# A change to a kernel

A Trainium2 kernel in raw Bass. Each change is traced through the code before it is run; then its result is given, and at the end why.

## The inputs

From the reference program:

~~~python
D_MODEL = 1024
BATCH = 1
SEQ = 256
DEPTH = 2
N_A_LAYERS = DEPTH // 2
N_B_LAYERS = DEPTH - N_A_LAYERS
D_FF = 2816
CONV_WIDTH = 3
N_HEADS = 16
N_KV_GROUPS = 4
HEADS_PER_GROUP = N_HEADS // N_KV_GROUPS
HEAD_DIM = D_MODEL // N_HEADS
N_BRANCH = 3
CMP_BLOCK = 32
CMP_STRIDE = 16
CMP_HIDDEN = 2 * HEAD_DIM
SLC_BLOCK = 64
N_SELECT = 16
WINDOW = 512
Q_BLOCK = 128
N_BUCKETS = 32
MAX_EXACT = N_BUCKETS // 2
MAX_DISTANCE = 4096
EPS = 1e-6
NEG = -1e30
BIG = 1e30
QBLK = 128
NORM_EPS = 1e-6
ROPE_BASE = 10000.0
MAX_POS_OFFSET = 4096
A_HEADS = 8
A_HEAD_DIM = 64
IDX_HEADS = 4
IDX_DIM = 64
DSA_TOPK = 256
A_WIDTH = A_HEADS * A_HEAD_DIM
B_HEADS = 4
B_QK_DIM = 64
B_V_DIM = 128
RET_CHUNK = 128
B_WIDTH = B_HEADS * B_V_DIM
C_HEADS = 4
C_QK_DIM = 64
C_V_DIM = 128
C_WIDTH = C_HEADS * C_V_DIM
D_HEADS = 8
D_NOPE_DIM = 64
D_ROPE_DIM = 32
D_V_DIM = 64
D_Q_LORA = 256
D_KV_LORA = 128
D_WIDTH = D_HEADS * D_V_DIM
EVEN_MIX_WIDTH = A_WIDTH + B_WIDTH
EVEN_IN = sum(EVEN_WIDTHS)
def setup_inputs(seed=0):
    out = dict(first_inputs(seed))
    for name, value in second_inputs(seed + 1).items():
        if name != "x":
            out[name + "_2"] = value
    return out
def setup_inputs(seed=0):
    import zlib
    import numpy as np
    out = dict(_drawn_inputs(seed))
    spreads = {}
    factors = {'ffn2_norm': 3.116,
     'attn_q_norm': 7.746,
     'kv_norm': 5.181,
     'k_norm': 7.448,
     'cmp_pe_k': 4.583,
     'post_norm_2': 3.446,
     'diff_subln_2': 6.727,
     'mla_q_norm_2': 8.0,
     'mla_kv_norm_2': 8.0}
    for name, (base, spread) in spreads.items():
        noise = np.random.default_rng([zlib.crc32(name.encode()), seed]).standard_normal(out[name].shape)
        drawn = base * np.exp(spread * noise) if base else spread * noise
        out[name] = __import__('jax').numpy.asarray(drawn.astype(out[name].dtype))
    for name, factor in factors.items():
        out[name] = (out[name] * factor).astype(out[name].dtype)
    return out
~~~

## The kernel

This version passes the check below. Parts that the changes do not touch are left out, as marked.

~~~python
from contextlib import ExitStack
import numpy as np
import concourse.bass as bass
from concourse import mybir
F32 = mybir.dt.float32
F32R = mybir.dt.float32r
BF16 = mybir.dt.bfloat16
I32 = mybir.dt.int32
ALU = mybir.AluOpType
ACT = mybir.ActivationFunctionType
AX = mybir.AxisListType.X
P = 128
T = 256
D = 1024
KT = D // P
# ... lines 16 to 26 left out
SQRT_D = 0.125
# ... lines 28 to 31 left out
C_ID, C_ONE, C_BLK, C_PB, C_PD, C_M, C_DEC, C_FRB, C_FRD, C_PM = (
    0, 128, 256, 384, 512, 640, 1024, 1024 + 4 * 384, 1025 + 4 * 384, 1026 + 4 * 384)
C_W = C_PM + 1
EW = 511
BW = 383
G_FFN1_0, G_FFN1_1, G_MIX_0, G_MIX_1, G_FFN2_0, G_FFN2_1, G_PRE_0, G_PRE_1, G_POST_0, G_POST_1, G_KV = range(11)
def shape_constants():
# ... lines 39 to 43 left out
    for m in range(P):
        lo = m % 64 < 32
        c[m + 32 if lo else m - 32, C_PB + m] = -1.0 if lo else 1.0
    for m in range(64, 96):
        lo = m < 80
# ... lines 49 to 74 left out
def build(nc, a, out):
    ctx = ExitStack()
    with ctx:
        def sb(name, shape, dt=F32):
            return ctx.enter_context(nc.sbuf_tensor(name, shape, dt))
        sems = {}
        def S(name):
            if name not in sems:
                sems[name] = ctx.enter_context(nc.semaphore(name))
            return sems[name]
        raw_a = sb("raw_a", [P, 2, KT, T])
        raw_b = sb("raw_b", [P, 2, D])
        wah, wal = sb("wah", [P, 2, KT, T], F32R), sb("wal", [P, 2, KT, T], F32R)
        wbh, wbl = sb("wbh", [P, 2, D], F32R), sb("wbl", [P, 2, D], F32R)
        hres = sb("hres", [P, KT, T])
        sqs = sb("sqs", [P, 512])
        cst = sb("cst", [P, C_W])
# ... lines 92 to 96 left out
        vecs = arena[:, 11].rearrange("p (a b) -> p a b", a=2)
        par = sb("par", [P, 160])
        gains = par[:, 0:88].rearrange("p (g t) -> p g t", t=KT)
        convw = par[:, 88:112].rearrange("p (w t) -> p w t", t=KT)
        gsub, gmq, gmk, gq, gk = par[:, 112:113], par[:, 113:115], par[:, 115:116], par[:, 116:117], par[:, 117:120]
        pe_kv = par[:, 128:160].rearrange("p (v j) -> p v j", v=2)
# ... lines 103 to 108 left out
        angles, turn = (arena[:, 8], arena[:, 12]), arena[:, 9]
        rope = sb("rope", [P, 4, T])
        eps = sb("eps", [P, 1])
        lut = sb("lut", [P, 1])
        rt = sb("rt", [P, 512])
        rstd = sb("rstd", [P, 512])
        tmp = sb("tmp", [P, 2, 512])
# ... lines 116 to 122 stand in the diff
        pbuf = sb("pbuf", [P, 6, 384])
        ptb = sb("ptb", [P, 4, 384])
        nmx = sb("nmx", [P, 2 * ND, 2])
        sm = sb("sm", [P, 2 * ND, 2])
        rs = sb("rs", [P, 2 * ND, 2])
        gates = sb("gates", [P, 2, 48])
        widx = sb("widx", [P, 2, 4])
        iwT = tmp[64:68, 1, 0:T]
        hcmp = sb("hcmp", [P, 2, 60])
        kcT = sb("kcT", [P, 60])
        vc = sb("vc", [NC, T])
# ... lines 134 to 139 stand in the diff
        def two_banks(i, rows, w):
            return psum[0:rows, 512 * i:512 * (i + 2)].rearrange("p (b c) -> p b c", b=2)[:, :, 0:w]
        fscr = nc.dram_tensor("bias_rows", (P, 16, BW), F32, kind="Internal").ap()
        def acc(o):
            return bank[o // 2][:, (o % 2) * T:(o % 2 + 1) * T]
        ident = cst[:, C_ID:C_ID + P]
        blk1 = cst[:, C_BLK:C_BLK + P]
        one1 = cst[:, C_ONE:C_ONE + P]
        causal = cst[:, C_M:C_M + 384]
# ... lines 149 to 155 left out
        blk = arena[:, 28:36].rearrange("p a c -> p (a c)")[:, 0:1920].rearrange("p (v j c) -> p v j c", v=2, j=16)
        frow = t384[:, :, :, :].rearrange("p a b c -> p (a b c)")
        sqm = arena[:, 36:44]
# ... lines 159 to 178 left out
        MIX = {"nsa": [qT[:, i] for i in range(8)],
# ... lines 180 to 183 left out
        w1s = (pbuf[:, :, :].rearrange("p a c -> p (a c)")[:, 0:16 * P].rearrange("p (j c) -> p j c", c=P),
# ... lines 185 to 262 left out
        for half in range(2):
# ... lines 264 to 281 left out
        def _(sp):
# ... lines 283 to 330 left out
            def load_a(dst, src):
                wa.wait_free(sp)
                s = wa.slot()
                sp.dma_start(dst(s), src).then_inc(wa.loaded[s], 16)
# ... lines 335 to 351 left out
            for tt in range(2):
                sp.dma_start(xn[:, tt, :], a["x"][0, tt * P:(tt + 1) * P, :]).then_inc(S("x_loaded"), 16)
# ... lines 354 to 394 left out
            for j in range(4):
                half, tt = j // 2, j % 2
# ... lines 397 to 401 left out
                sp.dma_start(out[0, tt * P:(tt + 1) * P, c], xn[:, tt, c]).then_inc(S("y_stored"), 16)
# ... lines 403 to 406 left out
        def fm(chunk, dst, silu_=False):
            return dict(chunk=chunk, kind="F", parts=[("F", 0, lambda w: w[:, 0:P], P), ("F", T, lambda w: w[:, P:T], P)],
                        moves=[(dst, whole, slice(0, P))],
                        silu=dst.rearrange("p t c -> p (t c)") if silu_ else None)
        def nat(chunk, col, n, dst, func=ACT.Copy):
# ... lines 412 to 454 left out
        def nsa_duos():
            duos = []
            for pair in range(8):
# ... lines 458 to 462 left out
                duos.append(dict(kind="cmp", q=q, k=[kcT[r, g * NC:(g + 1) * NC] for r in rows],
                                 bias=tcmp[:, :].rearrange("p (i n h) -> p h i n", i=2, h=16)[:, 2 * pair:2 * pair + 2],
                                 scale=SQRT_D, v=[vc[:, g * 64:(g + 1) * 64]] * 2, rows=rows, coef=gate[0],
                                 first=True, last=False, **tile))
                for br in range(2):
                    src = [kT if (g % 2) == half else kS for half in range(2)]
                    duos.append(dict(kind="full", q=q, k=[src[i][rows[i], 2 * br + g // 2] for i in range(2)],
                                     bias=t384[:, pair % 2, :, :], scale=SQRT_D,
# ... lines 471 to 473 left out
        def even_duos():
            duos = []
            rows = [slice(0, 64), slice(64, P)]
            for pair in range(4):
                duos.append(dict(kind="full", q=[eq[r, pair] for r in rows], k=[ek[r, pair] for r in rows],
                                 bias=dmask[:, None, :].to_broadcast([P, 2, 384]), scale=SQRT_D,
# ... lines 480 to 482 left out
        def odd_duos():
            duos = []
            bias = causal[:, None, :].to_broadcast([P, 2, 384])
            rows = [slice(0, 64), slice(64, P)]
            for h in range(4):
                v = [cv[:, t, h * P:(h + 1) * P] for t in range(2)]
                duos.append(dict(kind="full", q=[cq[r, h] for r in rows], k=[ck[r, h] for r in rows], bias=bias,
                                 scale=SQRT_D, v=[v, v], rows=[slice(0, P)] * 2, coef="lambda", first=True, last=True,
                                 tile=h, unit=h, gate=None))
            for pair in range(4):
                hs = (2 * pair, 2 * pair + 1)
                duos.append(dict(kind="full", q=[q96[0:96, h] for h in hs], k=[k96[0:96, h] for h in hs], bias=bias,
                                 scale=96 ** -0.5, v=[[mv[:, t, h * 64:(h + 1) * 64] for t in range(2)] for h in hs],
                                 rows=rows, coef=None, first=True, last=True, tile=4 + pair, unit=4 + pair,
                                 gate=dg[:, pair]))
# ... lines 498 to 511 left out
        def _(pe):
            wb = Ring("b")
            n = dict(half=0, rn=0, sq=0, sqn=0, pj=0, ffn=0, hid=0, sa=0, ps=0, res=4)
            mm = nc.tensor.matmul
            pe.sem_inc(wb.free, 2)
            def sum_squares(nacc, w, mat, src=None, dst=None):
                src = sqs[:, :] if src is None else src
                dst = bank[6] if dst is None else dst
                n["sq"] += 1
                pe.wait_ge(S("sq_ready"), n["sq"])
                if dst is bank[6]:
                    pe.wait_ge(S("rt_ready"), n["rn"])
                for t in range(nacc):
                    m = mm(dst[:, 0:w], mat, src[:, t * w:(t + 1) * w], start=t == 0, stop=t == nacc - 1)
                m.then_inc(S("ss_ready"), 1)
                n["rn"] += 1
            n["hn"] = 0
            def sum_residual():
                pe.wait_ge(S("rt_ready"), n["rn"])
                for j in range(4):
                    n["half"] += 1
                    pe.wait_ge(S("half_ready"), n["half"])
                    m = mm(bank[6][:, 0:T], one1, sqm[:, 2 * j, :], start=j == 0, stop=j == 3)
# ... lines 535 to 547 stand in the diff
                n["sqn"] += 4
            def wait_hn(k):
                if k % 2 == 0:
                    pe.wait_ge(S("hn_ready"), n["hn"] - 3 + k // 2)
            def mm3(dst, wh, wl, xh, xl, start, stop):
                mm(dst, wh, xh, start=start, stop=False)
                mm(dst, wh, xl, start=False, stop=False)
                return mm(dst, wl, xh, start=False, stop=stop)
            def open_bank(b):
                mm(bank[b][:, :], zero[:, 0:P], zero[:, :], start=True, stop=False)
            def close_bank(b):
                return mm(bank[b][:, :], zero[:, 0:P], zero[:, :], start=False, stop=True)
            def open_acc():
                for b in range(4):
                    mm(bank[b][:, :], zero[:, 0:P], zero[:, :], start=True, stop=False)
            def add_rows(i, u, xh, xl, chunks, tiles=None):
# ... lines 564 to 567 left out
                for o in range(KT):
                    c = slice(o * P, (o + 1) * P)
                    m = mm3(acc(o), th[:, c], tl[:, c], xh, xl, False,
                            last and o % 2 == 1 and o < KT - 1)
                    if o == KT - 1:
                        m.then_inc(wb.free, 1)
                        if last:
                            mm(acc(o), zero[:, 0:P], zero[:, 0:T], start=False, stop=True
                               ).then_inc(S("acc_ready"), 1)
                    elif last and o % 2:
                        m.then_inc(S("acc_ready"), 1)
            def ffn(sums=True, extra=lambda: None, halves=False):
                n["hn"] += 4
                def up(i, u):
# ... lines 582 to 607 stand in the diff
                    hs = (n["hid"] + u) % 2
# ... lines 609 to 615 stand in the diff
                    if not sums:
                        pe.wait_ge(S("gs_ready"), n["ffn"] + 3)
                staged(pe, FC, up, down, after_first)
                n["res"] += 4
                for k in ("ffn", "hid", "sa"):
                    n[k] += FC
                wb.advance(FC)
            def conv():
                n["hn"] += 4
                def gates_in(i, u):
                    pe.wait_ge(S("conv_ready"), u + 1 + 2 * i)
                    b = 4 + 2 * (u % 2)
                    if i is FIRST and u == 0:
                        s = n["sa"] % 2
                        pe.wait_ge(S("a_lo"), n["sa"] + 1)
                        for k in range(KT):
                            wait_hn(k)
                            if k == 0:
                                open_bank(b)
                            for g in range(2):
                                c = slice(g * P, (g + 1) * P)
                                mm3(bank[b][:, g * T:(g + 1) * T], wah[:, s, k, c], wal[:, s, k, c],
                                    hnh[:, k, :], hnl[:, k, :], False, False)
                        close_bank(b).then_inc(S("bc_ready"), 1)
                    for g, dst in enumerate((bank[b][:, 0:T], bank[b][:, T:2 * T], bank[b + 1][:, 0:T])):
                        if i is FIRST and u == 0 and g < 2:
                            continue
                        if g == 2 and u == 1:
                            pe.wait_ge(S("rt_ready"), n["rn"])
                        if g != 1:
                            pe.wait_ge(S("a_lo"), n["sa"] + 2 * u + g // 2 + 1 + 4 * i)
                        s, c = (n["sa"] + g // 2) % 2, slice(g % 2 * P, g % 2 * P + P)
                        for k in range(KT):
                            m = mm3(dst, wah[:, s, k, c], wal[:, s, k, c], hnh[:, k, :], hnl[:, k, :],
# ... lines 650 to 653 left out
                def down(i, u):
                    pe.wait_ge(S("conv_ready"), u + 3 + 2 * i)
                    hs = (n["hid"] + u) % 2
# ... lines 657 to 666 left out
            def project(name, between=lambda chunk: None):
                jobs = JOBS[name]
                n["hn"] += 4
                for idx, job in enumerate(jobs):
                    chunk = job["chunk"]
                    pe.wait_ge(S("a_lo"), n["sa"] + chunk + 1)
# ... lines 673 to 677 left out
                    if idx == 0:
# ... lines 679 to 685 left out
                        close_bank(at_b).then_inc(S("pj_ready"), 1)
# ... lines 687 to 705 left out
            def mix_out(name):
                pe.wait_ge(S("rt_ready"), n["rn"])
# ... lines 708 to 715 left out
            def attend(name, between=lambda st: None):
                duos = STAGES[name]
                M, d0, u0_ = len(duos), DBASE[name], UBASE[name]
                for st in range(M + LAG + 1):
# ... lines 720 to 756 left out
                    if st >= LAG + 1:
                        j = st - LAG - 1
                        g, du = d0 + j, duos[j]
                        gu = u0_ + du["unit"]
# ... lines 761 to 763 left out
                        if first and gu >= 2:
                            pe.wait_ge(S("o_evac"), gu - 1)
                        rows = du["rows"]
                        if du["kind"] == "cmp":
                            for i in range(2):
                                x = mm(o[rows[i], 0:T], v_[i], pt[i][0:NC, 0:T], start=first, stop=last)
                        elif du["coef"] == "lambda":
                            mm(o[:, 0:T], v_[0][0], pt[0][:, 0:T], start=True, stop=False)
                            x = mm(o[:, P:T], v_[0][1], pt[0][:, T:384], start=False, stop=True)
                        else:
                            for i in range(2):
                                mm(o[rows[i], 0:T], v_[i][0], pt[i][:, 0:T], start=first, stop=False)
                            for i in range(2):
                                x = mm(o[rows[i], P:T], v_[i][1], pt[i][:, T:384], start=False, stop=last)
# ... lines 778 to 780 left out
            pe.transpose(bank[6][:, 0:16], vecs[0:16, 0, :], cst[0:16, C_ID:C_ID + 16]).then_inc(S("par_turned"), 1)
            pe.wait_ge(S("x_loaded"), 32)
            for j in range(4):
                for t in range(2):
                    for tt in range(2):
                        x = pe.transpose(bank[j][:, t * T + tt * P:t * T + (tt + 1) * P],
                                         xn[:, tt, (2 * j + t) * P:(2 * j + t + 1) * P], ident)
# ... lines 788 to 790 left out
            mm(bank[7][0:16, 0:EW], rb[:, :], onehot[:, 0:EW], start=True, stop=True).then_inc(S("rows_ready"), 1)
            mm(bank[5][0:16, 0:EW], rb[:, :], onehot[:, EW:2 * EW], start=True, stop=True).then_inc(S("rows_ready"), 1)
            pe.wait_ge(S("par_ready"), 1)
            pe.wait_ge(S("turned_rows_copied"), 1)
            for i in range(2):
                for b in range(NC):
                    at = EW + 224 + P * i - 16 * b
                    x = pe.transpose(bank[6][:, (i * NC + b) * 16:(i * NC + b + 1) * 16], frow[0:16, at:at + P],
                                     cst[0:16, C_ID:C_ID + 16])
            x.then_inc(S("bias_ready"), 1)
            pe.wait_ge(S("zero_ready"), 1)
            pe.wait_ge(S("bias_copied"), 1)
# ... lines 803 to 809 stand in the diff
            ffn(extra=rest_of_parameters, halves=True)
            conv()
            ffn()
            def kv_between(c):
                if c in (3, 5):
                    sum_squares(1, 512, blk1)
            project("kv", kv_between)
# ... lines 817 to 829 stand in the diff
                    for g in range(4):
                        x = mm(bank[1][0:NC, g * 64:(g + 1) * 64], hcmp[:, 1, g * NC:(g + 1) * NC], w2v[:, :],
                               start=True, stop=True)
                    x.then_inc(S("kc_ready"), 1)
                else:
                    sum_squares(1, 60 if c == 1 else 512, blk1)
# ... lines 836 to 838 left out
            def nsa_between(st):
                if st == 1:
                    sum_squares(1, 512, blk1)
                elif st == 3:
                    pe.wait_ge(S("rt_ready"), n["rn"])
# ... lines 844 to 848 left out
            def index_scores(heads):
                for h in heads:
                    r = slice(64 * (h % 2), 64 * (h % 2) + 64)
                    if h >= 2:
                        pe.wait_ge(S("relu_ready"), h - 1)
                    for tt in range(2):
                        x = mm(bank[h % 2][:, tt * T:(tt + 1) * T], iq[r, h // 2, tt * P:(tt + 1) * P], ik[r, :],
                               start=True, stop=True)
                    x.then_inc(S("idx_ready"), 1)
            def retention_scores(heads):
                for h in heads:
                    r = slice(64 * (h % 2), 64 * (h % 2) + 64)
# ... lines 861 to 864 left out
                    mm(b[:, 0:T], k[:, 0:P], q, start=True, stop=True)
                    mm(b[:, T:384], k[:, P:T], q[:, P:T], start=True, stop=True).then_inc(S("ret_s"), 1)
# ... lines 867 to 876 left out
            def even_between(c):
# ... lines 878 to 883 left out
                elif c == 4:
                    wait_scaled(pe, PJ["q"] + 4)
                    pe.wait_ge(S("rt_ready"), n["rn"])
# ... lines 887 to 896 left out
                elif c == 7:
                    wait_finished(pe, PJ["q"] + 6)
                    pe.wait_ge(S("rt_ready"), n["rn"])
# ... lines 900 to 917 left out
            def odd_between(c):
# ... lines 919 to 935 left out
                elif c == 6:
                    pe.wait_ge(S("rt_ready"), n["rn"])
# ... lines 938 to 964 left out
            for j in range(4):
                half, tt = j // 2, j % 2
                if Y_BANK[j] == 6:
                    pe.wait_ge(S("rt_ready"), n["rn"])
# ... lines 969 to 972 left out
            for half in range(2):
                for t in range(4):
                    pe.wait_ge(S("y_part"), 4 * half + t + 1)
# ... lines 976 to 982 left out
        def _(act):
# ... lines 984 to 987 left out
            act.dma_start(cst[:, 0:C_BLK], a["consts"][:, 0:C_BLK]).then_inc(S("const_loaded"), 16)
            for dst, src in PARAMS[:NGAIN]:
                act.dma_start(dst, src).then_inc(S("gains_loaded"), 16)
            def hi_a(parts=1, w=T, i=0, u=0):
                wa.wait_loaded(act, i, u, parts)
                s = (n["sa"] + u) % 2
                act.activation(wah[:, s, :, 0:w], raw_a[:, wa.slot(u), :, 0:w], ACT.Copy).then_inc(S("a_hi"), 1)
            def hi_b(i=0, u=0):
# ... lines 996 to 998 left out
                act.activation(wbh[:, s], raw_b[:, s], ACT.Copy).then_inc(S("b_hi"), 1)
            def hi_row(c):
# ... lines 1001 to 1008 left out
                act.activation(row_tile(wbh, wah, c), row_tile(raw_b, raw_a, c), ACT.Copy).then_inc(S("b_hi"), 1)
# ... lines 1010 to 1024 left out
            def squares(srcs, dst=None):
                dst = sqs[:, :] if dst is None else dst
                at = 0
                act.wait_ge(S("ss_ready"), n["rn"])
# ... lines 1029 to 1032 left out
            def take_root(w, inv, dst=None, used=0, src=None):
                dst = rt if dst is None else dst
                src = bank[6] if src is None else src
                act.wait_ge(S("ss_ready"), n["rn"] + 1)
                act.wait_ge(S("rt_used"), n["rn"] - used)
                act.activation(dst[:, 0:w], src[:, 0:w], ACT.Sqrt, bias=eps[:, 0:1], scale=inv
                               ).then_inc(S("rt_ready"), 1)
                n["rn"] += 1
# ... lines 1041 to 1044 left out
            def root_residual(src, wait):
                act.wait_ge(S("ss_ready"), n["rn"])
                for j in range(4):
                    wait(j)
                    act.activation(sqm[:, 2 * j:2 * j + 2, :].rearrange("p t c -> p (t c)"), src(j), ACT.Square
                                   ).then_inc(S("sqn_ready"), 1)
                act.wait_ge(S("ss_ready"), n["rn"] + 1)
                act.wait_ge(S("rt_used"), n["rn"])
                act.activation(rt[:, 0:T], bank[6][:, 0:T], ACT.Sqrt, bias=eps[:, 0:1], scale=1.0 / D
                               ).then_inc(S("rt_ready"), 1)
                n["rn"] += 1
            def gained(g, j):
                for t in (2 * j, 2 * j + 1):
                    x = act.activation(hnh[:, t, :], hres[:, t, :], ACT.Copy, scale=gains[:, g, t:t + 1])
                x.then_inc(S("gh_ready"), 1)
            def square_residual(j):
                act.activation(sqm[:, 2 * j:2 * j + 2, :].rearrange("p t c -> p (t c)"),
                               hres[:, 2 * j:2 * j + 2, :].rearrange("p t c -> p (t c)"), ACT.Square
                               ).then_inc(S("sqn_ready"), 1)
            def deferred_norm(g):
                act.wait_ge(S("ss_ready"), n["rn"])
                for j in range(4):
                    act.wait_ge(S("res_ready"), 4 * n["res"] + 1 + j)
                    gained(g, j)
                    if j:
                        square_residual(j - 1)
                square_residual(3)
                load_root()
# ... lines 1073 to 1090 stand in the diff
                    if last is not None:
                        hi_first(after, last)
                    if more_b:
                        hi_b(i, u + 1)
                first()
                if sums:
# ... lines 1097 to 1103 stand in the diff
                head = 2 + max(tasks, default=0) // 2 * 2
                for c in range(head):
                    step(c // 2, c % 2, more_a=c > 0 or not sums)
                    if c in tasks:
                        tasks[c]()
                with act.Fori(head // 2, FC // 2 - 1) as i:
                    for u in range(2):
                        step(i, u)
                n["sa"] += FC
                wa.advance(FC, 2)
                step(FC // 2 - 1, 0, False, True, 0)
                step(FC // 2 - 1, 1, False, False, 1)
                n["ffn"] += FC
                wb.advance(FC)
            def conv(after):
# ... lines 1119 to 1129 left out
                root_pairs()
# ... lines 1131 to 1136 left out
                n["sa"] += 2 * KT
# ... lines 1138 to 1141 left out
            def project(name, between=lambda chunk: None):
                jobs = JOBS[name]
                n["pn"] += 1
                for idx, job in enumerate(jobs):
# ... lines 1146 to 1153 left out
                    elif job["silu"] is not None:
                        wait_scaled(act, n["pj"])
                        act.activation(job["silu"], job["silu"], ACT.Silu).then_inc(S("job_finished"), 1)
# ... lines 1157 to 1176 left out
            def attend(name, behind=lambda st: None):
                duos = STAGES[name]
                M, d0 = len(duos), DBASE[name]
                for st in range(M + LAG + 2):
# ... lines 1181 to 1198 left out
                    if st < M:
# ... lines 1200 to 1203 left out
                        for m in range(2):
                            r, p = 2 * (g % ND) + m, probs(g)[:, m]
                            for lo, hi, i in cuts:
                                x = act.activation(p[:, lo:hi], p[:, lo:hi], ACT.Exp,
                                                   scale=-1.0 if duos[st]["kind"] == "full" else 1.0,
                                                   bias=nmx[:, r, i:i + 1], accum_out=sm[:, r, i:i + 1])
# ... lines 1210 to 1223 left out
            act.activation(frow[0:16, 0:EW], bank[7][0:16, 0:EW], ACT.Copy, scale=1.0 / SQRT_D
# ... lines 1225 to 1232 left out
            for dst, src in PARAMS[6:]:
                act.dma_start(dst, src).then_inc(S("params_loaded"), 16)
            act.dma_start(cst[:, C_BLK:C_W], a["consts"][:, C_BLK:C_W]).then_inc(S("rest_loaded"), 16)
            act.dma_start(posi[:, :], a["positions_2"].to_broadcast([P, T])).then_inc(S("rest_loaded"), 16)
            def sines(i):
                act.wait_ge(S("ang_ready"), i + 1)
                act.activation(rope[:, 2 * i, :], angles[i], ACT.Sin, scale=0.5)
                act.activation(rope[:, 2 * i + 1, :], angles[i], ACT.Sin).then_inc(S("sin_ready"), 1)
            def copy_compressed_biases():
                act.wait_ge(S("bias_ready"), 1)
                act.activation(tcmp[:, 0:480], bank[6][:, 0:480], ACT.Copy).then_inc(S("tcmp_copied"), 1)
# ... lines 1244 to 1250 left out
            def pair(x, j):
                return [(x[:, 2 * j:2 * j + 2, :].rearrange("p t c -> p (t c)"), 512)]
            def kv_between(c):
                if c in (2, 4):
                    wait_scaled(act, n["pj"])
                    squares(pair(kT, c // 2 - 1))
                elif c in (3, 5):
                    take_root(512, 1.0 / 64)
            project("kv", kv_between)
            first_two("ffn")
            act.wait_ge(S("pj_ready"), n["pj"])
            for j in range(4):
# ... lines 1263 to 1269 stand in the diff
                if c == 0:
                    act.wait_ge(S("kc_ready"), 1)
                    act.activation(vc[:, :], bank[1][0:NC, 0:T], ACT.Copy)
                    link(act.activation(kcT[:, :], bank[0][:, 0:60], ACT.Copy))
                    squares([(kcT[:, :], 60)])
                else:
                    take_root(60 if c == 1 else 512, 1.0 / 64)
                    wait_scaled(act, PJ["kv"] + (1 if c == 1 else c + 1))
                    squares(pair(qT, c - 1))
# ... lines 1279 to 1285 left out
            def even_between(c):
                if c == 4:
                    act.wait_ge(S("widx_turned"), 1)
                    act.activation(widx[:, :, :].rearrange("p t h -> p (t h)"), bank[6][:, 0:8], ACT.Copy
                                   ).then_inc(S("widx_ready"), 1)
                if c in (4, 6):
                    for h in (c - 4, c - 3):
# ... lines 1293 to 1295 left out
                        act.activation(relus[h % 2], bank[h % 2][:, :].rearrange("p (t c) -> p t c", t=2), ACT.Relu,
                                       scale=1.0 / 16).then_inc(S("relu_ready"), 1)
                elif c in (7, 9):
                    for h in ((0, 1) if c == 7 else (2, 3)):
                        act.wait_ge(S("ret_o"), h + 1)
                        act.activation(bqk[:, h, :], bank[6 + h % 2][:, 0:T], ACT.Copy).then_inc(S("ret_out"), 1)
                if c in (12, 13):
                    take_root(512, 1.0 / P, (rt, sqs)[c - 12], c - 12)
# ... lines 1304 to 1315 left out
            def odd_between(c):
# ... lines 1317 to 1327 left out
                elif c == 5:
                    for j in range(4):
                        act.wait_ge(S("q96_mm"), j + 1)
                        act.activation(q96[0:96, 2 * j:2 * j + 2, :].rearrange("p t c -> p (t c)"),
                                       bank[j][0:96, :], ACT.Copy).then_inc(S("q96_evac"), 1)
                elif c == 6:
                    act.wait_ge(S("mv_mm"), 1)
                    for tt in range(2):
                        act.activation(mv[:, tt, :], bank[6 + tt][:, :], ACT.Copy).then_inc(S("mv_evac"), 1)
                elif c == 7:
                    for j in range(4):
                        act.wait_ge(S("k96_mm"), j + 1)
                        act.activation(k96[0:64, 2 * j:2 * j + 2, :].rearrange("p t c -> p (t c)"),
                                       bank[j][0:64, :], ACT.Copy).then_inc(S("k96_evac"), 1)
# ... lines 1342 to 1353 left out
            for j in (0, 1, 3):
                half, tt = j // 2, j % 2
# ... lines 1356 to 1359 left out
        def _(v):
# ... lines 1361 to 1364 left out
            v.sem_inc(S("gs_ready"), 2)
            v.sem_inc(S("conv_ready"), 2)
            def inverse_root(w):
                v.wait_ge(S("rt_ready"), n["rn"] + 1)
# ... lines 1369 to 1371 left out
            def inverse_rms(tokens=False):
                v.wait_ge(S("rt_ready"), n["rn"] + 1)
                lo = 0 if tokens else 2
# ... lines 1375 to 1379 left out
            def lo_a(w=T, i=0, u=0):
                v.wait_ge(S("a_hi"), n["sa"] + u + 1 + 2 * i)
                s = (n["sa"] + u) % 2
                v.tensor_tensor(wal[:, s, :, 0:w], raw_a[:, (n["ra"] + u) % 2, :, 0:w],
                                wah[:, s, :, 0:w].bitcast(F32), ALU.subtract).then_inc(S("a_lo"), 1)
                v.wait_ge(S("a_lo"), n["sa"] + u + 1 + 2 * i)
# ... lines 1386 to 1427 left out
            def fold_squares():
# ... lines 1429 to 1434 left out
                v.tensor_tensor(sqm[:, 0, :], sqm[:, 0, :], sqm[:, 1, :], ALU.add).then_inc(S("folded"), 1)
                n["sqn"] += 4
            def residual(scale, g=None):
                for b in range(4):
# ... lines 1439 to 1441 left out
                    v.scalar_tensor_tensor(h, bank[b][:, :], scale, h, ALU.mult, ALU.add
# ... lines 1443 to 1448 left out
            def post_residual(g, following=None, last=False):
                n["acc"] += 4
                for j in range(4):
                    n["sqn"] += 1
                    v.wait_ge(S("sqn_ready"), n["sqn"])
                    v.tensor_tensor(sqm[:, 2 * j, :], sqm[:, 2 * j, :], sqm[:, 2 * j + 1, :], ALU.add
# ... lines 1455 to 1462 left out
                for j in range(4):
                    for t in range(2):
                        x = v.scalar_tensor_tensor(tmp[:, j % 2, t * T:(t + 1) * T], acc(2 * j + t),
# ... lines 1466 to 1469 left out
                    v.tensor_tensor(h, h, tmp[:, j % 2, :], ALU.add).then_inc(S("res_ready"), 1)
                    if following is not None and j:
                        gained_lo(following, j - 1)
                if following is not None:
                    gained_lo(following, 3)
                    fold_squares()
            def ffn(after, sums=True, tasks={}):
                if sums:
# ... lines 1478 to 1487 stand in the diff
                    split(hidh[:, hs, :], hidl[:, hs, :], hf[:, hs, :]).then_inc(S("hid_ready"), 1)
                    if more:
                        lo_a(T, i, u + 2)
                head = max(tasks, default=-1) // 2 * 2 + 2
                for c in range(head):
                    step(c // 2, c % 2)
                    if c in tasks:
                        tasks[c]()
                base = link.n - 2 * head
                with v.Fori(head // 2, FC // 2 - 1) as i:
                    for u in range(2):
                        link.n = i * 4 + (base + 2 * u)
                        step(i, u)
                link.n = base + 2 * (FC - 2)
                advance_a(FC)
                step(FC // 2 - 1, 0, False)
                lo_first(after, 0)
                step(FC // 2 - 1, 1, False)
                n["ffn"] += FC
                n["hid"] += FC
                WB["n"] += FC
            wb_free = S("b_free")
            WB = dict(n=0)
            def conv(after):
                r2 = rstd[:, 0:T]
                link(v.memset(tmp[:, 0, 0:2], 0.0))
                def step(i, u, more=True, ahead=True):
                    c = 2 * i + u
                    hs = (n["hid"] + u) % 2
                    b = 4 + 2 * u
                    ub, y = tmp[:, 0, 0:T + 2], tmp[:, 1, 0:T]
                    v.wait_ge(S("bc_ready"), u + 1 + 2 * i)
                    link(v.tensor_tensor(silu[:, u, :], bank[b][:, T:2 * T], r2, ALU.mult))
# ... lines 1521 to 1523 left out
                    link(v.tensor_tensor(ub[:, 2:T + 2], silu[:, u, :], bank[b + 1][:, 0:T], ALU.mult))
                    link(v.tensor_scalar(y, ub[:, 2:T + 2], convw[:, 2, bass.ds(c, 1)], None, ALU.mult))
                    for w in (1, 0):
                        link(v.scalar_tensor_tensor(y, ub[:, w:w + T], convw[:, w, bass.ds(c, 1)], y,
                                                    ALU.mult, ALU.add))
# ... lines 1529 to 1531 left out
                    split(hidh[:, hs, :], hidl[:, hs, :], hf[:, hs, :]).then_inc(S("conv_ready"), 1)
# ... lines 1533 to 1536 left out
                def lo_conv(i, u, j):
                    at = n["sa"] + 2 * u + j + 1 + 4 * i
                    s, w = (n["sa"] + j) % 2, (2 - j) * P
                    v.wait_ge(S("a_hi"), at)
                    v.tensor_tensor(wal[:, s, :, 0:w], raw_a[:, (n["ra"] + j) % 2, :, 0:w],
                                    wah[:, s, :, 0:w].bitcast(F32), ALU.subtract).then_inc(S("a_lo"), 1)
                    v.wait_ge(S("a_lo"), at)
# ... lines 1544 to 1561 left out
            def attend(name, between=lambda st: None, behind=lambda st: None):
# ... lines 1563 to 1565 left out
                for st in range(M + back):
# ... lines 1567 to 1587 left out
                            link(v.scalar_tensor_tensor(p, s_, du["scale"], du["bias"], ALU.mult, ALU.add))
# ... lines 1589 to 1620 left out
                    if st >= back and duos[st - back]["last"]:
                        g, du = d0 + st - back, duos[st - back]
                        tile = du["tile"]
                        dst = MIX[name][tile]
                        v.wait_ge(S("pv_done"), g + 1)
                        src = bank[4 + (u0_ + du["unit"]) % 2][:, 0:T]
# ... lines 1627 to 1639 left out
                        elif name != "odd" or tile >= 4:
                            v.wait_ge(S("o_evac"), u0_ + du["unit"] + 1)
                            split(hnh[:, tile, :], hnl[:, tile, :], dst).then_inc(S("tile_ready"), 1)
# ... lines 1643 to 1646 left out
            def mix_rest(name):
                v.wait_ge(S("b_lo"), WB["n"] + 2 + POOL_LOWS[name])
                for c in range(POOL_LOWS[name], KT):
                    v.wait_ge(S("b_hi"), WB["n"] + c + 1)
                    v.tensor_tensor(row_tile(wbl, wal, c), row_tile(raw_b, raw_a, c), row_tile(wbh, wah, c).bitcast(F32),
                                    ALU.subtract).then_inc(S("b_lo"), 1)
                WB["n"] += KT
            v.memset(eps[:, :], EPS).then_inc(S("eps_ready"), 1)
            v.memset(zero[:, :], 0.0).then_inc(S("zero_ready"), 1)
            v.wait_ge(S("par_turned"), 1)
            v.tensor_copy(par[:, 0:16], bank[6][:, 0:16]).then_inc(S("par_ready"), 1)
# ... lines 1658 to 1662 left out
            for half in range(2):
                for j in (2 * half, 2 * half + 1):
                    v.wait_ge(S("res_ready"), j + 1)
                    gained_lo(G_FFN1_0, j)
                if half == 0:
                    v.wait_ge(S("rows_ready"), 2)
                    v.tensor_copy(frow[0:16, EW:2 * EW], bank[5][0:16, 0:EW]).then_inc(S("turned_rows_copied"), 1)
                k = slice(4 * half, 4 * half + 4)
                v.wait_ge(S("first_hi"), half + 1)
                v.tensor_tensor(wal[:, 0, k, :], raw_a[:, 0, k, :], wah[:, 0, k, :].bitcast(F32), ALU.subtract
                                ).then_inc(S("first_lo"), 1)
            v.wait_ge(S("first_lo"), 2)
            v.sem_inc(S("a_lo"), 1)
            v.sem_inc(S("a_free"), 1)
            fold_squares()
            lo_first("ffn", 1)
            def copy_parameters():
                v.wait_ge(S("par_turned"), 2)
                v.tensor_copy(par[:, 16:120], bank[6][:, 16:120])
                link(v.tensor_copy(par[:, 128:160], bank[6][:, 128:160]))
                v.sem_inc(S("par_ready"), 1)
            def reduce_angle(ang, col):
                link(v.tensor_copy(ang, posi[:, :]))
                link(v.tensor_scalar(ang, ang, cst[:, col:col + 1], None, ALU.mult))
                link(v.tensor_scalar(turn[:, :], ang, 1.0 / (2 * np.pi), MAGIC, ALU.mult, ALU.add))
                link(v.tensor_scalar(turn[:, :], turn[:, :], -MAGIC, None, ALU.add))
                for part in (PI_A, PI_B, PI_C):
                    link(v.scalar_tensor_tensor(ang, turn[:, :], -part, ang, ALU.mult, ALU.add))
                link(v.tensor_scalar(ang, ang, float(np.float32(3.14159)), float(np.float32(-3.14159)),
                                     ALU.min, ALU.max))
                v.sem_inc(S("ang_ready"), 1)
            def cosines(i):
# ... lines 1695 to 1697 left out
                link(v.tensor_scalar(c, c, -2.0, 1.0, ALU.mult, ALU.add))
# ... lines 1699 to 1722 left out
            ffn("q", sums=False)
# ... lines 1724 to 1737 left out
            def late_queries(st):
                if st in (6, 9, 12, 15):
                    j, t = 2 + (st - 6) // 6, (st // 3) % 2
                    if t == 0:
                        v.wait_ge(S("rt_ready"), n["rn"] + 1)
# ... lines 1743 to 1783 left out
            def group_root(j):
                v.wait_ge(S("rt_ready"), n["rn"] + 1)
# ... lines 1786 to 1793 left out
            SPANS = {1: (0, T), 0: (T, P)}
            def best(tt, rounds):
                lo, w = SPANS[tt]
# ... lines 1797 to 1903 left out
            def c_norm(j):
                v.wait_ge(S("rt_ready"), n["rn"] + (1, 2)[j == 0])
# ... lines 1906 to 1923 left out
        def _(g):
            g.sem_inc(S("b_lo"), 2)
            n = dict(b=0, sa=0)
            def after_first_a(name):
                g.wait_ge(S("a_lo"), n["sa"] + 2)
# ... lines 1929 to 1940 left out
            for dst, src in PARAMS[NGAIN:6]:
                g.dma_start(dst, src).then_inc(S("norms_loaded"), 16)
            g.wait_ge(S("rb_one"), 1)
            g.dma_start(lamp[:, :, :], a["diff_lambda_2"].to_broadcast([P, 4, 64])).then_inc(S("lamp_loaded"), 16)
            after_first_a("ffn")
            for c in range(FC):
# ... lines 1947 to 1949 left out
                if c % 2 and c < 16:
                    q = slice(8 * (c - 1), 8 * (c + 1))
                    g.dma_start(fscr[q].rearrange("q h m -> h q m"),
                                frow[0:16, None, 0:BW].to_broadcast([16, 16, BW])).then_inc(S("bias_stored"), 16)
# ... lines 1954 to 1964 left out
            for w in range(2):
                for gr in range(4):
                    for b in range(2):
                        src = raw if gr % 2 == b else raws
# ... lines 1969 to 2023 left out
~~~

## The check

Each version is built for the chip and then run in the instruction-level simulator with its race detector on. The run must end, and the outputs must be finite and agree with the reference within bounds. A version can fail by a data race, a semaphore race, a deadlock, NaN or inf, wrong values, a read of memory that it has not written, or a refusal by the build. The simulator fills memory that was never written with NaN and refuses most reads of bytes that still belong to an earlier tile.

## Change 1, to the kernel above

~~~diff
--- before.py
+++ after.py
@@ -116,7 +116,8 @@
         gate_hid = sb("gate_hid", [P, 4, T])
         silu, hf = gate_hid[:, 0:2], gate_hid[:, 2:4]
         hidh, hidl = sb("hidh", [P, 2, T], F32R), sb("hidl", [P, 2, T], F32R)
-        hnh, hnl = sb("hnh", [P, KT, T], F32R), sb("hnl", [P, KT, T], F32R)
+        hn2 = sb("hn2", [P, 2, KT, T], F32R)
+        hnh, hnl = hn2[:, 0], hn2[:, 1]
         zero = sb("zero", [P, 512], BF16)
         rms = sb("rms", [P, T + 2])
         rtok, rln = rms[:, 0:2], rms[:, 2:T + 2]
@@ -134,6 +135,13 @@
         top8 = sb("top8", [P, 8])
         psum = ctx.enter_context(nc.psum_tensor("psum", [P, 8 * 512], F32))
         bank = [psum[:, 512 * i:512 * (i + 1)] for i in range(8)]
+        halves_sb = ptb[:, :, :].rearrange("p a c -> p (a c)")[:, 0:1024].rearrange("p (b g c) -> p b g c", b=2, g=2)
+        def up_banks(p):
+            return bank[4 + p], bank[7]
+        def up_halves(p, half):
+            lo = 512 * (4 + p)
+            both = psum[:, lo:lo + 512 * (4 - p)].rearrange("p (b c) -> p b c", c=512)
+            return both[:, 0:4 - p:3 - p, half * T:(half + 1) * T]
         def probs(g):
             s = g % ND
             return pbuf[:, 2 * s:2 * s + 2, :] if s < 3 else tmp[:, :, 0:384]
@@ -535,13 +543,13 @@
                 m.then_inc(S("ss_ready"), 1)
                 n["rn"] += 1
                 n["sqn"] += 4
-            def sum_folded(tokens=False):
+            def sum_folded(tokens=False, dst=bank[7]):
                 n["ps"] += 1
                 pe.wait_ge(S("folded"), n["ps"])
                 pe.wait_ge(S("rt_ready"), n["rn"])
-                m = mm(bank[7][:, T:2 * T], one1, sqm[:, 0, :], start=True, stop=True)
+                m = mm(dst[:, T:2 * T], one1, sqm[:, 0, :], start=True, stop=True)
                 for tt in range(2 if tokens else 0):
-                    m = mm(bank[7][:, T - 2 + tt:T - 1 + tt], sqm[:, 0, tt * P:(tt + 1) * P], one1[:, 0:1],
+                    m = mm(dst[:, T - 2 + tt:T - 1 + tt], sqm[:, 0, tt * P:(tt + 1) * P], one1[:, 0:1],
                            start=True, stop=True)
                 m.then_inc(S("ss_ready"), 1)
                 n["rn"] += 1
@@ -582,26 +590,25 @@
                     if not (halves and i is FIRST and u == 0):
                         pe.wait_ge(S("a_lo"), n["sa"] + u + 1 + 2 * i)
                     pe.wait_ge(S("gs_ready"), n["ffn"] + u + 1 + 2 * i)
-                    s, at = (n["sa"] + u) % 2, 4 + (n["ffn"] + u) % 2
-                    b = bank[at]
+                    s, pair = (n["sa"] + u) % 2, up_banks((n["ffn"] + u) % 2)
+                    def product(g, k):
+                        c = slice(g * P, (g + 1) * P)
+                        mm(pair[g][:, :], wah[:, s, k, c], hn2[:, :, k, :], start=k == 0, stop=False)
+                        return mm(pair[g][:, 0:T], wal[:, s, k, c], hnh[:, k, :], start=False, stop=k == KT - 1)
                     if i is FIRST and u == 0:
                         for k in range(KT):
                             if halves and k % 4 == 0:
                                 pe.wait_ge(S("first_lo"), k // 4 + 1)
                             wait_hn(k)
-                            if k == 0:
-                                open_bank(at)
                             for g in range(2):
-                                c = slice(g * P, (g + 1) * P)
-                                mm3(b[:, g * T:(g + 1) * T], wah[:, s, k, c], wal[:, s, k, c],
-                                    hnh[:, k, :], hnl[:, k, :], False, False)
-                        close_bank(at).then_inc(S("gu_ready"), 1)
+                                m = product(g, k)
+                        m.then_inc(S("gu_ready"), 1)
                         return
                     for g in range(2):
-                        c = slice(g * P, (g + 1) * P)
+                        if g == 1:
+                            pe.wait_ge(S("gs_ready"), n["ffn"] + u + 2 + 2 * i)
                         for k in range(KT):
-                            m = mm3(b[:, g * T:(g + 1) * T], wah[:, s, k, c], wal[:, s, k, c],
-                                    hnh[:, k, :], hnl[:, k, :], k == 0, k == KT - 1)
+                            m = product(g, k)
                     m.then_inc(S("gu_ready"), 1)
                 def down(i, u):
                     pe.wait_ge(S("hid_ready"), n["ffn"] + u + 3 + 2 * i)
@@ -609,7 +616,7 @@
                     add_rows(i, u, hidh[:, hs, :], hidl[:, hs, :], FC)
                 def after_first():
                     if sums:
-                        sum_folded()
+                        sum_folded(dst=bank[6])
                     extra()
                     pe.wait_ge(S("res_ready"), n["res"])
                     open_acc()
@@ -803,7 +810,7 @@
             def rest_of_parameters():
                 pe.wait_ge(S("params_loaded"), 16 * (NPAR - 6))
                 pe.wait_ge(S("norms_loaded"), 16 * (6 - NGAIN))
-                pe.wait_ge(S("tcmp_copied"), 1)
+                pe.wait_ge(S("rt_ready"), n["rn"])
                 pe.transpose(bank[6][:, 0:120], vecs[0:120, 0, :], cst[0:120, C_ID:C_ID + 120])
                 pe.transpose(bank[6][:, 128:160], vecs[0:32, 1, :], cst[0:32, C_ID:C_ID + 32]
                              ).then_inc(S("par_turned"), 1)
@@ -817,13 +824,10 @@
             pe.wait_ge(S("cmp_w_loaded"), 32)
             for v in range(2):
                 pe.wait_ge(S("blk_ready"), 8 * (v + 1))
-                if v == 1:
-                    pe.wait_ge(S("rt_ready"), n["rn"])
                 for j in range(16):
-                    x = mm(bank[7 - v][:, 0:60], w1s[v][:, j, :], blk[:, v, j, :], start=j == 0, stop=j == 15)
+                    x = mm(bank[v][:, 0:60], w1s[v][:, j, :], blk[:, v, j, :], start=j == 0, stop=j == 15)
                 x.then_inc(S("cmp_ready"), 1)
-            ffn(sums=False)
-            pe.wait_ge(S("hcmp_ready"), 2)
+            ffn(sums=False, extra=lambda: pe.wait_ge(S("hcmp_ready"), 2))
             def q_between(c):
                 if c == 0:
                     mm(bank[0][:, 0:60], w2k[:, :], hcmp[:, 0, :], start=True, stop=True)
@@ -1073,18 +1077,20 @@
                 n["res"] += 1
             def load_root():
                 link(act.activation(lut[:, :], eps[:, :], ACT.Sqrt))
-            def root_pairs(tokens=False):
+            def root_pairs(tokens=False, src=bank[7]):
                 act.wait_ge(S("ss_ready"), n["rn"] + 1)
                 act.wait_ge(S("rt_used"), n["rn"])
                 lo = 0 if tokens else 2
-                act.activation(rt[:, lo:T + 2], bank[7][:, T - 2 + lo:2 * T], ACT.Sqrt, bias=eps[:, 0:1], scale=1.0 / D
+                act.activation(rt[:, lo:T + 2], src[:, T - 2 + lo:2 * T], ACT.Sqrt, bias=eps[:, 0:1], scale=1.0 / D
                                ).then_inc(S("rt_ready"), 1)
                 n["rn"] += 1
             def ffn(after, sums=True, tasks={}, first=lambda: None, root_first=False):
                 hi_b()
                 def step(i, u, more_a=True, more_b=True, last=None):
                     gs = (n["ffn"] + u) % 2
-                    act.wait_ge(S("gs_ready"), n["ffn"] + u + 3 + 2 * i)
+                    act.wait_ge(S("gu_ready"), n["ffn"] + u + 1 + 2 * i)
+                    act.activation(halves_sb[:, gs], up_halves(gs, 1), ACT.Copy).then_inc(S("low_copied"), 1)
+                    act.wait_ge(S("gu_scaled"), n["ffn"] + u + 1 + 2 * i)
                     act.activation(silu[:, gs, :], tmp[:, gs, 0:T], ACT.Silu).then_inc(S("silu_ready"), 1)
                     if more_a:
                         hi_a(2, T, i, u + 2)
@@ -1097,7 +1103,7 @@
                     act.wait_ge(S("gu_ready"), n["ffn"] + 1)
                     if not root_first:
                         hi_a(2, T, 0, 2)
-                    root_pairs()
+                    root_pairs(src=bank[6])
                     if root_first:
                         hi_a(2, T, 0, 2)
                     link(act.activation(lut[:, :], eps[:, :], ACT.Silu))
@@ -1263,7 +1269,7 @@
                 gained(G_FFN1_1, j)
             for v in range(2):
                 act.wait_ge(S("cmp_ready"), v + 1)
-                act.activation(hcmp[:, v, :], bank[7 - v][:, 0:60], ACT.Gelu_apprx_tanh).then_inc(S("hcmp_ready"), 1)
+                act.activation(hcmp[:, v, :], bank[v][:, 0:60], ACT.Gelu_apprx_tanh).then_inc(S("hcmp_ready"), 1)
             ffn("q", sums=False)
             deferred_norm(G_MIX_1)
             def q_between(c):
@@ -1478,10 +1484,12 @@
                     inverse_rms()
                 def step(i, u, more=True):
                     hs, gs = (n["hid"] + u) % 2, (n["ffn"] + u) % 2
-                    v.wait_ge(S("gu_ready"), n["ffn"] + u + 1 + 2 * i)
-                    v.tensor_tensor(tmp[:, gs, :].rearrange("p (g c) -> p g c", g=2),
-                                    bank[4 + gs][:, :].rearrange("p (g c) -> p g c", g=2),
-                                    rln[:, None, :].to_broadcast([P, 2, T]), ALU.mult).then_inc(S("gs_ready"), 1)
+                    gu = tmp[:, gs, :].rearrange("p (g c) -> p g c", g=2)
+                    v.wait_ge(S("low_copied"), n["ffn"] + u + 1 + 2 * i)
+                    v.tensor_tensor(gu, up_halves(gs, 0), halves_sb[:, gs], ALU.add).then_inc(S("gs_ready"), 1)
+                    v.wait_ge(S("gs_ready"), n["ffn"] + u + 3 + 2 * i)
+                    v.tensor_tensor(gu, gu, rln[:, None, :].to_broadcast([P, 2, T]), ALU.mult
+                                    ).then_inc(S("gu_scaled"), 1)
                     v.wait_ge(S("silu_ready"), n["ffn"] + u + 1 + 2 * i)
                     link(v.tensor_tensor(hf[:, hs, :], silu[:, gs, :], tmp[:, gs, T:2 * T], ALU.mult))
                     v.wait_ge(wb_free, WB["n"] + u + 1 + 2 * i)
~~~

### Trace

1. The hunks in order:
- hnh and hnl become the two planes of one F32R tensor hn2 [P, 2, KT, T].
- halves_sb is a 1024-column view of ptb; up_banks and up_halves name banks 4+p and 7.
- sum_folded gets a dst, bank 7 by default.
- ffn's up uses gate bank 4 or 5 and up bank 7, a 512-column product, and a second gs_ready wait.
- after_first calls sum_folded(dst=bank[6]).
- rest_of_parameters drops the tcmp_copied wait and waits on rt_ready.
- The compression products move from banks 7 and 6 to banks 0 and 1; the hcmp_ready wait becomes ffn's extra.
- ACT: root_pairs gets a src; step copies the high halves (low_copied) and waits gu_scaled; hcmp reads bank v.
- Vector: step adds the halves (gs_ready), then scales them (gu_scaled).

2. View arithmetic. For p=0, lo=2048, the slice is 2048:4096, four banks, and 0:4:3 picks 0 and 3, so banks 4 and 7. For p=1, lo=2560, the slice is 2560:4096, three banks, and 0:3:2 picks 0 and 2, so banks 5 and 7. half=1 takes columns 256:512. halves_sb needs 1024 of ptb's 4*384=1536 columns. hn2 has the size of the two old tensors. The views are in bounds.

3. The product. `mm(pair[g][:, :], wah[...], hn2[:, :, k, :], start=k == 0, stop=False)` streams 2*256=512 columns, one full bank: wah*hnh on the left, wah*hnl on the right. The next matmul adds wal*hnh on the left. Left plus right equals the former three terms. At k=0 the start clears the bank and writes all 512 columns, so k=1..7 accumulate. Does the right half lack its stop? The PSUM page of the Trainium skill says last_mm has no observable effect on accumulation, and add_rows also stops on only one half of a bank opened whole. In the FIRST branch g alternates between different banks, so neither start clears the other group. The numbers hold.

4. Bank reuse. gs_ready starts at 2. Chunk c waits ffn+c+1 for the gate bank (chunk c-2 evacuated) and ffn+c+2 before g=1 (chunk c-1 evacuated). Trips: c=1 needs ffn+3, reached by the vector add of chunk 0; c=10 needs ffn+12, the add of chunk 9; c=21 needs ffn+23, the add of chunk 20. That add waits low_copied, so gs_ready also covers ACT's copy. For c=0 of a later ffn, wait_hn depends on a residual that needed every hidden chunk, so bank 7 is drained from the previous ffn.

5. Could the new g=1 wait deadlock with sums? Chunk 0's add follows inverse_rms, which needs root_pairs, which needs sum_folded. If `after_first` ran after up(1), there would be a cycle. staged is left out, but conv waits `rt_ready` at n["rn"] in gates_in for u == 1, g == 2 to reuse bank 7 after the folded sum, which places that callback after the first up only. No cycle shows.

6. ACT and Vector steps. ACT for chunk c waits gu_ready, copies, then waits gu_scaled ffn+c+1. Vector waits low_copied ffn+c+1, adds, waits gs_ready ffn+c+3 (its own add; 2+ffn+c+1), scales in place, and increments gu_scaled. ACT has waited gu_scaled for c-1 before copying c, so slot c%2 of halves_sb was already read for c-2. silu reads tmp after gu_scaled. The vector add has one PSUM and one SBUF input, which is legal. These close.

7. The compression products in banks 0 and 1. open_acc in the following ffn writes banks 0..3 after `extra()`, which waits hcmp_ready 2, and that counts ACT's reads of both banks. The banks that the jobs of project("kv") write are named in left-out lines; no fault follows from the printed ones.

8. Bank 6 in the first ffn. Who owns it then? PE transposes the compressed biases: for i=0..1, b=0..14, into `bank[6][:, (i * NC + b) * 16:...]`, so columns 0:480, then bias_ready. ACT reads them with `act.activation(tcmp[:, 0:480], bank[6][:, 0:480], ACT.Copy).then_inc(S("tcmp_copied"), 1)`. Before the change PE's next bank 6 write was in rest_of_parameters, behind `pe.wait_ge(S("tcmp_copied"), 1)`; sum_folded wrote bank 7.

9. After the change, after_first runs sum_folded(dst=bank[6]) before extra(). Its write is `mm(dst[:, T:2 * T], one1, sqm[:, 0, :], start=True, stop=True)`, columns 256:512, overlapping the bias block in 256:480. Its waits are folded >= 1 and rt_ready >= n["rn"]. In the first ffn n["rn"] is 0 as far as the printed lines count, so the second wait is empty.

10. Does folded order the copy? fold_squares on Vector follows first_lo and consumes ACT's sqn_ready for the input squares. It would cover the copy only if ACT issued the copy before those squares. copy_compressed_biases is defined late, after the parameter DMAs; its call is in left-out lines. ffn has a `first` hook just before root_pairs, and the new rt_ready wait in rest_of_parameters can replace tcmp_copied exactly when the copy sits there. The squares precede ffn, so folded does not cover the copy.

11. Do PE's other waits cover it? `bias_copied` is a different semaphore, awaited before ffn, and fits ACT's frow copy out of bank 7; had it covered tcmp, the old tcmp_copied wait would have had no purpose. The first chunk waits first_lo, hn_ready and gs_ready, which name no tcmp copy. The new rt_ready wait comes after the folded-sum matmul. Thus PE's write and ACT's read of bank 6, columns 256:480, have no edge between them. Even when ACT is early in time, the detector sees an unordered pair; the Trainium skill's PSUM page also makes same-bank overlap of two engines an error.

12. Weighing. The products, views and bank 7 handshake close. The folded sum in bank 6 before the compressed-bias copy is ordered is the fault met first, in the first ffn; wrong bias values would be only a late-schedule consequence. The one reservation is the unseen call site of the copy. The forecast is a data race.

Verdict before the run: it fails with a data race (chance of passing: 21 in 100).

### Result

The version failed with a data race.

~~~text
PsumBankConflict: PSUM bank conflict (core 0): Activation READ(psum) and the earlier PE WRITE(psum) both use PSUM bank 6, partitions 0-31, and nothing orders them: the earlier instruction is PE instruction #82 and engine Activation is only synchronized with PE instructions through #49.
Prior Instruction I-771 :  PE Matmult wait:S[rt_ready]>=0 out=[dt.float32@psum_set+3328:[[4096, 128], [1, 256]]] in=[dt.float32@arena_set+9216:[[11264, 128], [1, 256]], dt.float32@cst_set+128:[[2563, 128], [1, 128]]] start_tensor_calc=True stop_tensor_calc=True tile_size=(128, 128) tile_position=(0, 0)  update:S[ss_ready]++1
Current Instruction I-5867 : ACT Activation wait:S[bias_ready]>=1 out=[dt.float32@tcmp_set:[[480, 128], [1, 480]]] in=[dt.float32@psum_set+3072:[[4096, 128], [1, 480]], 0, 1, 0] func=ActivationFunctionType.Copy  update:S[tcmp_copied]++1
~~~

## Trying a fix

Steps 8 to 11 found this fault: PE #82, I-771, is `sum_folded(dst=bank[6])`, columns 256:512; I-5867 is the `tcmp` copy of columns 0:480. PE counts 19 + 30 = 49 through `bias_ready`. The sum must wait for `tcmp_copied`.

~~~diff
--- before.py
+++ after.py
@@ -617,4 +617,5 @@
                 def after_first():
                     if sums:
+                        pe.wait_ge(S("tcmp_copied"), 1)
                         sum_folded(dst=bank[6])
                     extra()
~~~

The wait orders ACT's bank 6 read before the sum. A cycle is unlikely: ACT is synchronized only through #49, while chunk 0 ends at #81 and the sum is #82, so the copy precedes ACT's waits on `gu_ready` and `ss_ready`. In later calls the wait already holds. The remaining risk is a hidden second fault: the `ptb` alias, the simulator's view of the split banks, or left-out users of banks 0, 1 and 7. Chance of passing: 79 in 100.

The patched version passed the check.

The pass confirms that `tcmp_copied` before the bank 6 sum closes the race without a deadlock; the patched version was not run on a chip. The patch cures the fault and keeps the whole change. It gives up letting the first folded sum run beside the copy in bank 6. In later blocks with sums the wait already holds. The aliasing of `ptb` and the left-out users of banks 0, 1 and 7 brought no second fault.

## Why change 1 failed

The rule comes from the message and the PSUM page of the Trainium skill: two engines on one bank and quadrant need an order, whichever columns they touch. Before the change the sum went to bank 7, and PE's next write to bank 6 stood behind `pe.wait_ge(S("tcmp_copied"), 1)`. The change moved the sum and deleted that wait.

A chip could be harmed: overlap in time raises `PSUM_COLLISION` with wrong data, and a matmul that lands first overwrites biases not yet copied. Neither was run on a chip.

The trace in hindsight. The forecast was right. Step 9 decided it, with steps 8, 10 and 11 ruling out cover.

Step 5's order rests on the left-out `staged` body. The message bears it out: chunk 0 issues 8 * 2 * 2 = 32 products, PE #50 to #81, and the sum is #82. Step 10's place for the copy in the `first` hook and step 11's reading of `bias_copied` are guesses from names, since the call site and increment are left out. Step 10's "exactly when" is too strict: the new `rt_ready` wait can replace the old one wherever ACT issues the copy before `root_pairs`, not only in the hook. The message settles that no such edge covers PE #82, and that the copy comes before ACT's waits on `gu_ready` and `ss_ready`.

The patched version keeps the gate and up banks and the second `gs_ready` wait, and it ends with right values. So step 4's handshake on bank 7 and step 5's finding of no cycle hold in the run.

To carry over. When a result is moved to another PSUM bank, list the accesses of that bank by other engines, reads and writes, on the quadrants that the result touches, and find the wait or chain of waits that orders each of them before or after the new write. Check also whether the same change deletes that wait or leaves it behind a later instruction.
